# A change to a kernel

A Trainium2 kernel in raw Bass. Each change is traced through the code before it is run; then its result is given, and at the end why.

## The inputs

From the reference program:

~~~python
D_MODEL = 1024
BATCH = 1
SEQ = 256
DEPTH = 4
DEC_BATCH = 8
DEC_SEQ = 8
PAST_LEN = 1024
PAGE_SIZE = 128
N_HEADS = 16
HEAD_DIM = D_MODEL // N_HEADS
D_FF = 2816
RMS_EPS = 1e-6
ROPE_THETA = 10000.0
N_MIXERS = 4
LAYER_PATTERN = ('chunk_mlp', 'swa', 'short_conv', 'nsa')
CM_WIDTH = D_MODEL
CM_CHUNK = 128
CM_GROUPS = 4
SWA_KV_HEADS = 2
SWA_WINDOW = 128
SC_WIDTH = D_MODEL
SC_CONV_W = 3
NSA_KV_HEADS = 2
NSA_CMP_LEN = 32
NSA_CMP_STRIDE = 16
NSA_CMP_HIDDEN = 256
NSA_SEL_LEN = 64
NSA_SEL_TOP = 16
NSA_WINDOW = 128
NSA_Q_BLOCK_PROMPT = 64
NSA_Q_BLOCK_SAMPLE = 1
NEG_INF = -1e30
FORCE_SCORE = 1e9
kernel_name = 'hybrid_chunkmlp_swa_shortconv_nsa_decode_step'
_drawn_inputs = setup_inputs
def setup_inputs(seed: int = 0) -> dict:
    key = jax.random.key(seed)
    ks = iter(jax.random.split(key, 32))
    def nrm(shape, scale):
        return jax.random.normal(next(ks), shape, jnp.float32) * scale
    n_pages = PAST_LEN // PAGE_SIZE
    n_used = DEC_BATCH * n_pages
    n_pool = n_used + n_used // 4
    qd = N_HEADS * HEAD_DIM
    page_table = jax.random.permutation(next(ks), n_pool)[:n_used].reshape(DEC_BATCH, n_pages).astype(jnp.int32)
    return {
        'x_prompt': nrm((BATCH, SEQ, D_MODEL), 1.0),
        'x_sample': nrm((DEC_BATCH, DEC_SEQ, D_MODEL), 1.0),
        'cache_swa_kv': nrm((DEC_BATCH, SWA_WINDOW, 2, SWA_KV_HEADS, HEAD_DIM), 1.0),
        'state_conv': nrm((DEC_BATCH, SC_CONV_W - 1, SC_WIDTH), 1.0),
        'cache_nsa_kv': nrm((n_pool, PAGE_SIZE, 4, NSA_KV_HEADS, HEAD_DIM), 1.0),
        'cache_nsa_win_kv': nrm((DEC_BATCH, NSA_WINDOW, 2, NSA_KV_HEADS, HEAD_DIM), 1.0),
        'page_table': page_table,
        'norm_g': 1.0 + nrm((DEPTH, 3, D_MODEL), 0.05),
        'final_norm_g': 1.0 + nrm((D_MODEL,), 0.05),
        'ffn_in': nrm((DEPTH, 2, D_MODEL, 2 * D_FF), D_MODEL ** -0.5),
        'ffn_out': nrm((DEPTH, 2, D_FF, D_MODEL), D_FF ** -0.5),
        'cm_w_in': nrm((D_MODEL, 2 * CM_WIDTH), D_MODEL ** -0.5),
        'cm_norm_g': 1.0 + nrm((CM_WIDTH,), 0.05),
        'cm_w_s': nrm((CM_GROUPS, CM_CHUNK, CM_CHUNK), CM_CHUNK ** -0.5),
        'cm_b_s': 1.0 + nrm((CM_GROUPS, CM_CHUNK), 0.1),
        'cm_w_out': nrm((CM_WIDTH, D_MODEL), CM_WIDTH ** -0.5),
        'swa_w_qkv': nrm((D_MODEL, qd + 2 * SWA_KV_HEADS * HEAD_DIM), D_MODEL ** -0.5),
        'swa_sinks': nrm((N_HEADS,), 1.0),
        'swa_w_o': nrm((qd, D_MODEL), qd ** -0.5),
        'sc_w_in': nrm((D_MODEL, 3 * SC_WIDTH), D_MODEL ** -0.5),
        'sc_conv_w': nrm((SC_CONV_W, SC_WIDTH), SC_CONV_W ** -0.5),
        'sc_w_out': nrm((SC_WIDTH, D_MODEL), SC_WIDTH ** -0.5),
        'nsa_w_in': nrm((D_MODEL, qd + 6 * NSA_KV_HEADS * HEAD_DIM + 3 * N_HEADS), D_MODEL ** -0.5),
        'nsa_cmp_w1': nrm((2, NSA_CMP_LEN, HEAD_DIM, NSA_CMP_HIDDEN), (NSA_CMP_LEN * HEAD_DIM) ** -0.5),
        'nsa_cmp_pe': nrm((2, NSA_CMP_LEN, HEAD_DIM), 0.5),
        'nsa_cmp_w2': nrm((2, NSA_CMP_HIDDEN, HEAD_DIM), NSA_CMP_HIDDEN ** -0.5),
        'nsa_w_o': nrm((qd, D_MODEL), qd ** -0.5),
    }
def setup_inputs(seed=0):
    import zlib
    import numpy as np
    out = dict(_drawn_inputs(seed))
    spreads = {}
    factors = {}
    for name, (base, spread) in spreads.items():
        noise = np.random.default_rng([zlib.crc32(name.encode()), seed]).standard_normal(out[name].shape)
        drawn = base * np.exp(spread * noise) if base else spread * noise
        out[name] = jnp.asarray(drawn.astype(out[name].dtype))
    for name, factor in factors.items():
        out[name] = (out[name] * factor).astype(out[name].dtype)
    return out
~~~

## The kernel

This version passes the check below. Parts that the changes do not touch are left out, as marked.

~~~python
from contextlib import ExitStack
import numpy as np
import concourse.bass as bass
from concourse import mybir
F32 = mybir.dt.float32
F32R = mybir.dt.float32r
I32 = mybir.dt.int32
ACT = mybir.ActivationFunctionType
ALU = mybir.AluOpType
AX = mybir.AxisListType
P = 128
D = 1024
# ... lines 13 to 15 left out
T = NP_TOK + NS_TOK
NB, NQ = 8, 8
# ... lines 18 to 34 left out
def const_tables():
    c = {}
    eye = np.eye(P, dtype=np.float32)
    c["ident"] = eye
# ... lines 39 to 47 left out
    pos = np.concatenate([np.arange(NP_TOK), np.tile(PAST + np.arange(NQ), NB)]).astype(np.float32)
# ... lines 49 to 59 left out
    c["m_new"] = np.concatenate([np.where((k // NQ == b) & (k % NQ <= s), 0.0, NEG) for b in range(NB)], 1)
# ... lines 61 to 83 left out
def program(nc, A, O, schedule):
    ctx = ExitStack()
    with ctx:
# ... lines 87 to 103 left out
        x_hi = sb("x_hi", [P, KT, T], F32R)
# ... lines 105 to 122 left out
        kcmp_s = sb("kcmp_s", [P, NB, 64])
        pages = sb("page_table", [1, NB * NPAGES], I32)
        vcmp_s = sb("vcmp_s", [64, NB, P])
# ... lines 126 to 129 left out
        sc_prev = sb("sc_prev", [P, KT, 2 * NB])
# ... lines 131 to 135 left out
        bank = [ctx.enter_context(nc.psum_tensor(f"bank{i}", [P, 512], F32)) for i in range(8)]
# ... lines 137 to 158 left out
        def cst(name):
            a, n = COLS[name]
            return const[:, a:a + n]
# ... lines 162 to 172 left out
        std_ready = sem("std_ready")
# ... lines 174 to 257 left out
        def pe_norm(pe, norm):
            pe.wait_ge(ssum_step, 17 * norm + 17)
            if norm:
                pe.wait_ge(std_ready, norm)
            pe.matmul(bank[4][:, 0:T], cst("ones"), ssum[:, :], start=True, stop=True).then_inc(stat_ready, 1)
        def pe_in(pe, st):
            n0, g0, norm = st["n0"], st["g0"], st["norm"]
            def chunk(c, i=0, operand=None):
                one = n0 + c in narrow
                for half in range(1 if one else 2):
                    n, g = n0 + c, g0 + 2 * c + half
                    mm = pe_half(pe, n, half, g, x_hi, x_lo, i=i, step=2, gstep=4, operand=operand if half == 0 else None)
# ... lines 270 to 292 left out
        def act_std(act, norm):
# ... lines 294 to 296 left out
            act.activation(std[:, :], bank[4][:, 0:T], ACT.Sqrt, bias=cst("eps"), scale=1.0 / D).then_inc(std_ready, 1)
        def act_x_hi(act, norm, m):
            act.activation(x_hi[:, bass.ds(m, 1), :], x[:, bass.ds(m, 1), :], ACT.Copy,
# ... lines 300 to 333 left out
        def dve_rstd(dve, norm):
            dve.wait_ge(std_ready, norm + 1)
            dve.reciprocal(rstd[:, :], std[:, :]).then_inc(rstd_ready, 1)
            dve.wait_ge(rstd_ready, norm + 1)
        def dve_x_lo(dve, norm, m):
            dve.scalar_tensor_tensor(out=x_lo[:, bass.ds(m, 1), :], in0=x[:, bass.ds(m, 1), :],
                                     scalar=gains[:, norm, bass.ds(m, 1)], in1=x_hi[:, bass.ds(m, 1), :].bitcast(F32),
# ... lines 341 to 432 left out
        def pe_final(pe):
            pe.wait_ge(ssum_step, 17 * final_norm + 17)
            pe.wait_ge(std_ready, final_norm)
            pe.matmul(bank[4][:, 0:T], cst("ones"), ssum[:, :], start=True, stop=True).then_inc(stat_ready, 1)
# ... lines 437 to 444 left out
        for st in stages:
# ... lines 446 to 517 left out
        def act_cm_in(act, st):
# ... lines 519 to 533 left out
            for c in range(6):
# ... lines 535 to 540 left out
                if c == 4:
                    act.wait_ge(vstat_ready, 1)
                    act.activation(vstd[:, 0:2], bank[7][:, 0:2], ACT.Sqrt, bias=cst("eps"), scale=1.0 / D)
                    act.activation(vstd[0:NS_TOK, 2:3], bank[7][0:NS_TOK, 2:3], ACT.Sqrt, bias=cst("eps")[0:NS_TOK, :], scale=1.0 / D)
                    act.activation(vstd_s[:, :], bank[7][:, NS_TOK:2 * NS_TOK], ACT.Sqrt, bias=cst("eps"), scale=1.0 / D)                        .then_inc(vstd_ready, 1)
# ... lines 546 to 558 left out
        def dve_cm_in(dve, st):
            n0, g0 = st["n0"], st["g0"]
            def scales():
# ... lines 562 to 567 left out
                tri = cst("tri").rearrange("p (a j) -> p a j", a=1).broadcast_to([P, 4, P])
# ... lines 569 to 571 left out
                tri = cst("tri")[0:NS_TOK, 0:NS_TOK].rearrange("p (a j) -> p a j", a=1).broadcast_to([NS_TOK, 4, NS_TOK])
# ... lines 573 to 635 left out
        def pe_cm(pe, st):
            n0, g0, norm = st["n0"], st["g0"], st["norm"]
            def turned(m):
# ... lines 639 to 641 left out
                for c in range(3):
                    w = P if c < 2 else NS_TOK
                    t = pe.transpose(bank[5 + m % 2][0:w, P * c:P * c + P], cm_v[:, m, P * c:P * c + w], cst("ident"))
                t.then_inc(vt_turned, 1)
            def squares():
                pe.wait_ge(vsum_step, 17)
                for c in range(3):
                    w = P if c < 2 else NS_TOK
                    pe.matmul(bank[7][0:w, c:c + 1], vsum[:, P * c:P * c + w], cst("ones")[:, 0:1], start=True, stop=True)
                pe.matmul(bank[7][:, NS_TOK:2 * NS_TOK], cst("ones"), vsum[:, NP_TOK:T], start=True, stop=True).then_inc(vstat_ready, 1)
# ... lines 652 to 661 left out
            for c in range(st["chunks"]):
                for half in range(2):
                    operand = (lambda k: pe.wait_ge(xlo_ready, KT * norm + k + 1)) if c == half == 0 else None
                    pe_half(pe, n0 + c, half, g0 + 2 * c + half, x_hi, x_lo, operand=operand).then_inc(half_used, 1)
# ... lines 666 to 674 left out
        Z_COLS = 2 + NP_TOK + NB * (NQ + 2)
        if "sc" in kinds:
# ... lines 677 to 683 left out
            sc_end = area("sc_end", [P, KT, 2 + 2 * NB])
# ... lines 685 to 723 left out
                for f in range(2):
                    m, g = 2 * (c // 3) + f, g0 + 2 * c + f
                    if c % 3 and m >= 2:
                        dve.wait_ge(z_ready, m - 1)
                    dst = (sc_b[:, m:m + 1, :], sc_c[:, f:f + 1, :], sc_h[:, f:f + 1, :])[c % 3]
                    dve_take3(dve, n0 + c, f, g, dst)
                dve_split(dve, n0 + RAW + c)
                if c % 3 == 0 and c:
                    convolve(2 * (c // 3) - 2)
                    convolve(2 * (c // 3) - 1)
            convolve(KT - 2)
            convolve(KT - 1)
            dve.tensor_copy(sc_end[:, :, 0:2], sc_z[:, :, NP_TOK:NP_TOK + 2]).then_inc(sc_kept, 1)
            dve.tensor_copy(sc_end[:, :, 2:].rearrange("p m (b s) -> p m b s", s=2),
                            sc_z[:, :, 2 + NP_TOK:].rearrange("p m (b s) -> p m b s", s=NQ + 2)[:, :, :, NQ:NQ + 2])\
                .then_inc(sc_kept, 1)
        def pool_sc_in(pool, st):
            pool.wait_ge(sc_landed, 32)
            pool.memset(sc_z[:, :, 0:2], 0.0)
            pool.tensor_copy(sc_z[:, :, 2 + NP_TOK:].rearrange("p m (b s) -> p m b s", s=NQ + 2)[:, :, :, 0:2],
                             sc_prev[:, :, :].rearrange("p m (b s) -> p m b s", s=2)).then_inc(z_clear, 1)
            pool.wait_ge(z_clear, 1)
            def by_sequence(a, s=NQ):
                return a.rearrange("p (b s) -> p b s", s=s)
            def product(m):
                f = m % 2
                pool.wait_ge(evacuated, st["g0"] + 6 * (m // 2) + 5 + f)
                pool.tensor_tensor(sc_z[:, m, 2:2 + NP_TOK], sc_c[:, f, 0:NP_TOK], sc_h[:, f, 0:NP_TOK], ALU.mult)
                pool.tensor_tensor(by_sequence(sc_z[:, m, 2 + NP_TOK:], NQ + 2)[:, :, 2:NQ + 2], by_sequence(sc_c[:, f, NP_TOK:]),
                                   by_sequence(sc_h[:, f, NP_TOK:]), ALU.mult).then_inc(z_ready, 1)
            def gated(m):
                f = m % 2
                cv = sc_cv[:, f, :]
                pool.wait_ge(cv_step, 3 * m + 3)
                if m >= 2:
                    pool.wait_ge(mixer_ready, st["mixer_base"] + m - 1)
                pool.tensor_tensor(sc_y[:, f, 0:NP_TOK], sc_b[:, m, 0:NP_TOK], cv[:, 0:NP_TOK], ALU.mult)
                pool.tensor_tensor(by_sequence(sc_y[:, f, NP_TOK:]), by_sequence(sc_b[:, m, NP_TOK:]),
                                   by_sequence(cv[:, NP_TOK + 2:], NQ + 2)[:, :, 0:NQ], ALU.mult).then_inc(sc_y_ready, 1)
            def remainder(m):
                pool.wait_ge(sc_hi, m + 1)
                pool.tensor_tensor(h_lo[:, m, :], sc_y[:, m % 2, :], h_hi[:, m, :].bitcast(F32), ALU.subtract)\
                    .then_inc(mixer_ready, 1)
            for m in range(0, KT + 2, 2):
                for step, at in ((product, m), (remainder, m - 2), (gated, m)):
                    for f in range(2):
                        if 0 <= at < KT:
                            step(at + f)
        act_primed, dve_primed, pool_primed, pe_primed = [], [], [], []
        if kinds & {"swa", "nsa"}:
            rot_turned = sem("rot_turned")
            rot_sin = sem("rot_sin")
            rot_cos = sem("rot_cos")
            rope_ready = sem("rope_ready")
            rot_s, rot_c = gate_in, up
        n_rope = 0
        for st in stages:
            st["rope"] = n_rope
            n_rope += {"swa_in": 9, "nsa_in": 10}.get(st["kind"], 0)
        def flat1(a):
# ... lines 784 to 790 stand in the diff
                    pe.wait_ge(evacuated, g0 + turns[r][0] + 1)
                    pe.wait_ge(rot_sin, st["rope"] + r + 1)
                    pe.matmul(bank[5 + r % 2][:, 0:T], cst("perm"), flat1(src), start=True, stop=True).then_inc(rot_turned, 1)
            for c in range(st["chunks"]):
                one = n0 + c in narrow
                for half in range(1 if one else 2):
                    operand = (lambda k: pe.wait_ge(xlo_ready, KT * norm + k + 1)) if c == half == 0 else None
                    pe_half(pe, n0 + c, half, g0 + 2 * c + half, x_hi, x_lo, operand=operand).then_inc(half_used, 2 if one else 1)
                if c == 0:
                    pe_norm(pe, norm)
# ... lines 801 to 806 stand in the diff
            def turned(c):
                for r, _, dst in turns_of(turns, c):
                    at = st["rope"] + r
                    dve.wait_ge(rot_turned, at + 1)
                    dve.wait_ge(rope_ready, at + 1)
                    dve.tensor_tensor(rot_s[:, r % 2, :], bank[5 + r % 2][:, 0:T], cst("sin"), ALU.mult).then_inc(rot_sin, 1)
                    dve.wait_ge(rot_sin, at + 3)
                    dve.wait_ge(rot_cos, at + 1)
                    dve.tensor_tensor(flat1(dst), rot_c[:, r % 2, :], rot_s[:, r % 2, :], ALU.add).then_inc(rope_ready, 1)
            dve_rstd(dve, st["norm"])
            for c in range(st["chunks"]):
                one = n0 + c in narrow
                for half in range(1 if one else 2):
                    dve_take3(dve, n0 + c, half, g0 + 2 * c + half, outs[2 * c + half], count=2 if one else 1)
                dve_split(dve, n0 + RAW + c)
                turned(c - 1)
                if between and c in between:
                    between[c]()
            turned(st["chunks"] - 1)
        def pool_turns(pool, st, turns):
            for r, (tile, src, _) in enumerate(turns):
                at = st["rope"] + r
                pool.wait_ge(evacuated, st["g0"] + tile + 1)
                pool.wait_ge(rope_ready, at + 1)
                pool.tensor_tensor(rot_c[:, r % 2, :], flat1(src), cst("cos"), ALU.mult).then_inc(rot_cos, 1)
        def dve_take3(dve, n, half, g, dst, i=0, step=0, gstep=0, count=1):
            dve.wait_ge(half_used, 2 * n + half + 1 + 2 * step * i)
            dve.tensor_tensor(dst, bank[g % BANKS][:, 0:T].rearrange("p (a t) -> p a t", a=1),
                              rstd[:, :].rearrange("p (a t) -> p a t", a=1), ALU.mult).then_inc(evacuated, count)
        def queries(q, t, rows, grp=None):
            return q[:, bass.ds(t, 1), rows].rearrange("p a t -> p (a t)")
        def sample_rows(q, grp, b):
            return q[HD * grp:HD * grp + HD, 0:KT, bass.ds(NP_TOK + NQ * b, NQ)]
        def sample_queries(q, b):
            return q[:, 0:KT, bass.ds(NP_TOK + NQ * b, NQ)].rearrange("p (g t) s -> p g t s", g=1).broadcast_to([P, 2, KT, NQ])
        def rounds(engine, order, steps):
            def run(r, k, now=True, ahead=True):
                for *when, u, names in order:
                    if ahead if when else now:
                        for name in names.split():
                            if name in steps:
                                at = r + 1 if when else r
                                steps[name](PRIME + 3 * at + u + 1, u, at, (k + 1) % 2 if when else k)
            run(-1, 1, now=False)
            with engine.Fori(0, 3) as j:
                for k in range(2):
                    run(2 * j + k, k)
            run(6, 0)
            run(7, 1, ahead=False)
        SWA_ROUND = (
            ("next", 0, "scores mask"), ("next", 1, "scores"), (0, "turn copies"), (1, "turn"), (2, "turn"),
            ("next", 0, "negate"), (0, "values"), ("next", 2, "scores"), (1, "copies"), ("next", 1, "mask"),
            (1, "values"), ("next", 1, "negate"), (2, "copies"), ("next", 2, "mask"),
            (0, "outs"), ("next", 0, "exps"), ("next", 2, "negate"), (0, "remainder"), (1, "outs"),
            ("next", 0, "total"), ("next", 1, "exps"), ("next", 2, "exps"),
            (2, "values"), ("next", 0, "scale"), ("next", 1, "total"), ("next", 2, "total"), (2, "outs"),
            ("next", 1, "scale"), ("next", 2, "scale"), (1, "remainder"), (2, "remainder"))
        KEYS = (2 * P, 4 * P, P + NS_TOK)
        if "swa" in kinds:
            area = Area()
            at_q = area("at_q", [P, KT, T])
            at_kv = area("at_kv", [P, 2, T])
            swa_turns = [(0, at_kv[:, 0:1, :], at_kv[:, 0:1, :])]
            swa_turns += [(2 + t, at_q[:, t:t + 1, :], at_q[:, t:t + 1, :]) for t in range(KT)]
            at_vt = area("at_vt", [P, 2, P])
            at_vs = area("at_vs", [NS_TOK, P])
            at_kc = area("at_kc", [P, NB, P])
            at_vc = area("at_vc", [P, NB, P])
            at_qst = area("at_qst", [P, 3, P])
            at_vst = area("at_vst", [P, P])
            at_p = area("at_p", [P, 3, 512])
            at_pt = area("at_pt", [P, 3, 512])
            at_mx, at_neg, at_esk, at_es, at_sum, at_rec = (area("at_" + n, [P, 3, 2])
                                                            for n in ("mx", "neg", "esk", "es", "sum", "rec"))
            at_snk = area("at_snk", [P, 3, 2])
            at_none = area("at_none", [P, 1])
            at_msk = area("at_msk", [P, P + NS_TOK])
            at_sink = area("at_sink", [P, 17])
            at_sink8 = area("at_sink8", [P, 17])
            turned_bank, out_bank = [bank[5], bank[6], bank[5]], [bank[7], bank[4], bank[7]]
            swa_landed = sem("swa_landed")
            swa_passed = sem("swa_passed")
            v_turned = sem("v_turned")
            vt_ready = sem("vt_ready")
            sink_ready = sem("sink_ready")
            q_staged = sem("q_staged")
            s_ready = sem("s_ready")
            masked = sem("masked")
            at_step = [sem(f"at_step{u}") for u in range(3)]
            vst_staged = sem("vst_staged")
            neg_ready = sem("neg_ready")
            exp_ready = sem("exp_ready")
            p_ready = sem("p_ready")
            p1_ready = [sem(f"p1_ready{u}") for u in range(2)]
            pt_turned = sem("pt_turned")
            pt_copied = sem("pt_copied")
            o_ready = sem("o_ready")
            o_hi = sem("o_hi")
            o_lo = sem("o_lo")
            pool_primed += [q_staged]
            pe_primed += [s_ready, pt_turned, o_ready]
            dve_primed += [masked, neg_ready, p_ready, o_lo]
            act_primed += [exp_ready, pt_copied, o_hi]
        def groups(u):
            return at_p[:, u, 0:KEYS[u]].rearrange("p (g j) -> p g j", g=2)
        def scores_at(u, grp):
            return bank[2 * u + grp][:, 0:P * (u + 1)]
        def sp_swa_load(sp):
            sp.wait_ge(evacuated, swa_st["g0"])
            for dst, name in ((at_kc, "swa_k"), (at_vc, "swa_v")):
                sp.dma_start(dst[:, :, :], A[name]).then_inc(swa_landed, 16)
            sp.dma_start(at_sink[:, :], A["sinks"]).then_inc(swa_landed, 16)
            sp.dma_start(O["swa_passed"], A["swa_old"][:, NQ:P, :]).then_inc(swa_passed, 16)
        def sp_swa_store(sp):
            sp.wait_ge(rope_ready, 2 + swa_st["rope"] + 9)
            sp.dma_start(O["swa_kv"], at_kv[:, :, :]).then_inc(mix_stored["swa"], 16)
        def pe_swa(pe, st):
            def turn_values():
                pe.wait_ge(evacuated, st["g0"] + 2)
                for c in range(3):
# ... lines 927 to 933 stand in the diff
                pe.wait_ge(q_staged, V)
                pe.wait_ge(masked, V - (1, 3, 2)[u])
                out, q = bank[0], at_qst[:, u, :]
                if u < 2:
                    for grp in range(2):
                        rows = slice(HD * grp, HD * grp + HD)
                        mm = pe.matmul(scores_at(u, grp), at_qst[rows, u, :], at_kv[rows, 0, 0:P * (u + 1)], start=True, stop=True)
                else:
                    pe.matmul(out[:, 0:P], q, flat1(at_kc[:, bass.ds(r, 1), :]), start=True, stop=True)
                    mm = pe.matmul(out[:, P:P + NS_TOK], q, at_kv[:, 0, NP_TOK:T], start=True, stop=True)
                mm.then_inc(s_ready, 1)
            def turn(V, u, r, k):
                pe.wait_ge(p_ready, V)
                if u < 2:
                    pe.wait_ge(p1_ready[u], r + 1)
                pe.wait_ge(pt_copied, V - (1, 3, 2)[u])
                out = turned_bank[u]
                if u < 2:
                    for m in range(2 * (u + 1)):
                        tr = pe.transpose(out[:, P * m:P * m + P], at_p[:, u, P * m:P * m + P], cst("ident"))
                else:
                    pe.transpose(out[:, 0:P], at_p[:, u, 0:P], cst("ident"))
                    tr = pe.transpose(out[0:NS_TOK, P:2 * P], at_p[:, u, P:P + NS_TOK], cst("ident"))
                tr.then_inc(pt_turned, 1)
            def values(V, u, r, k):
                pe.wait_ge(pt_copied, V)
                pe.wait_ge(o_lo, V - (1, 2, 2)[u])
                out = out_bank[u][:, 0:P]
                if u < 2:
                    for c in range(u + 1):
                        for grp in range(2):
                            rows, m = slice(HD * grp, HD * grp + HD), (u + 1) * grp + c
                            mm = pe.matmul(out[rows, :], at_vt[:, c, rows], at_pt[:, u, P * m:P * m + P],
                                           start=(c == 0), stop=(c == u))
                else:
                    pe.wait_ge(vst_staged, r + 1)
                    pe.matmul(out, at_vst[:, :], at_pt[:, u, 0:P], start=True, stop=False)
                    mm = pe.matmul(out, at_vs[:, :], at_pt[0:NS_TOK, u, P:2 * P], start=False, stop=True)
                mm.then_inc(o_ready, 1)
            rounds(pe, SWA_ROUND, dict(scores=scores, turn=turn, values=values))
        def act_swa(act, st):
            act_std(act, st["norm"])
            for c in range(3):
                act_split(act, st["n0"] + RAW + c)
            act.wait_ge(v_turned, 1)
            act.activation(at_vt[:, :, :], bank[7][:, 0:2 * P].rearrange("p (c n) -> p c n", c=2), ACT.Copy).then_inc(vt_ready, 1)
            act.activation(at_vs[:, :], bank[7][0:NS_TOK, 2 * P:3 * P], ACT.Copy).then_inc(vt_ready, 1)
            for c in range(3, st["chunks"]):
                act_split(act, st["n0"] + RAW + c)
            def exps(V, u, r, k):
                act.wait_ge(neg_ready, V)
                if u < 2:
                    parts = [groups(u)[:, grp, :] for grp in range(2)]
                else:
                    parts = [at_p[:, u, 0:KEYS[u]]]
                for c, p in enumerate(parts):
                    act.activation(p, p, ACT.Exp, bias=at_neg[:, u, c:c + 1], scale=SCALE, accum_out=at_sum[:, u, c:c + 1])
                w = len(parts)
                act.wait_ge(at_step[u], 3 * r + 1)
# ... lines 993 to 1018 left out
        def dve_swa(dve, st):
            dve_in_turning(dve, st, [at_kv[:, t:t + 1, :] for t in range(2)] + [at_q[:, t:t + 1, :] for t in range(KT)], swa_turns)
# ... lines 1021 to 1025 left out
            def mask(V, u, r, k):
# ... lines 1027 to 1029 left out
                for grp in range(1 + (u < 2)):
                    if u < 2:
                        p, scored, seen = groups(u)[:, grp, :], scores_at(u, grp), cst("m_band")[:, P - P * u:2 * P]
# ... lines 1033 to 1071 left out
        def pool_swa(pool, st):
            pool.wait_ge(evacuated, st["g0"])
            pool.tensor_copy(at_msk[:, 0:P], cst("m_old"))
            pool_turns(pool, st, swa_turns)
# ... lines 1076 to 1078 left out
            def stage_queries(V, u, r, k):
# ... lines 1080 to 1085 left out
                else:
                    pool.wait_ge(masked, V - 3)
                    pool.tensor_tensor(at_qst[:, u, :].rearrange("p (g t s) -> p g t s", g=2, s=NQ), sample_queries(at_q, r),
                                       cst("bd").rearrange("p (g t s) -> p g t s", g=2, s=NQ), ALU.mult)
                    new = cst("m_new").rearrange("p (b k) -> p b k", b=NB)[:, bass.ds(r, 1), :]
# ... lines 1091 to 1100 left out
        if "nsa" in kinds:
# ... lines 1102 to 1143 left out
            nsa_turns = [(t, n_kv[:, t:t + 1, :], n_kv[:, t:t + 1, :]) for t in (2, 4)]
            nsa_turns += [(KT + t, n_q[:, t:t + 1, :], n_qr[:, t:t + 1, :]) for t in range(KT)]
# ... lines 1146 to 1149 left out
            n_sg = r2("n_sg", [P, NB, 3])
            n_vt = [xh(f"n_vt{a}", [P, 2, P]) for a in range(2)]
            n_wk = xh("n_wk", [P, NB, P])
            n_qst = xh("n_qst", [P, 2, 2, P])
            n_wv = xl("n_wv", [P, NB, P])
# ... lines 1155 to 1186 left out
            n_lay_step = sem("n_lay_step")
# ... lines 1188 to 1190 left out
            nmasked = sem("nmasked")
# ... lines 1192 to 1208 left out
            dve_primed += [nmasked, no_lo]
# ... lines 1210 to 1397 left out
            act_gelu_past(act, 6)
            act_gelu_past(act, 7)
            act_keep_past(act, 2, 1)
            act_keep_past(act, 3, 0)
            act_keep_past(act, 3, 1)
        def sp_nsa_load(sp):
            sp.dma_start(O["win_passed"], A["win_old"][:, NQ:P, :]).then_inc(win_passed, 16)
        def sp_nsa_store(sp):
            sp.wait_ge(evacuated, nsa_st["g0"] + nsa_st["groups"])
            sp.dma_start(n_wk[:, :, :], A["win_k"]).then_inc(win_landed, 16)
            sp.dma_start(n_wv[:, :, :], A["win_v"]).then_inc(win_landed, 16)
            sp.wait_ge(nhid_turned, 2)
            with sp.Fori(0, NB // 2) as i:
                for u in range(2):
                    of_round = [sp.value_load(pages[0:1, bass.ds(2 * NPAGES * i + NPAGES * u + r, 1)], min_val=0, max_val=n_pages - 1)
                                for r in range(NPAGES)]
                    sp.wait_ge(no_ready, PRIME + 3 * (u - 1) + 6 * i)
                    for r, pg in enumerate(of_round):
                        sp.dma_start(n_sel[:, u, r:r + 1, :], A["pool_sel"][bass.ds(pg, 1)].rearrange("a p n -> p a n"))\
                            .then_inc(sel_landed[u], 16)
            sp.wait_ge(rope_ready, 2 + nsa_st["rope"] + 10)
            sp.dma_start(O["nsa_kv"], n_kv[:, :, :]).then_inc(mix_stored["nsa"], 16)
        NSA_ROUND = (
            (2, "inverse"), (0, "values"), (2, "exps block_probs importance"), (0, "remainder"), (2, "block_scores"),
            (1, "turn"), (2, "block_mask"), ("next", 0, "scores"), (0, "outs"), (2, "select"),
            ("next", 0, "mask maxima"), (2, "sel_inverse"), ("next", 0, "negate"), (1, "copies values"),
            (2, "sel_exps scale"), ("next", 0, "exps"), (1, "outs"), ("next", 1, "mask"), (2, "copies"),
            (1, "remainder"), ("next", 1, "scores"), (2, "turn"), ("next", 1, "exps"), ("next", 2, "keep"),
            ("next", 1, "maxima"), ("next", 2, "scores"), ("next", 1, "negate"), ("next", 0, "inverse gate scale"),
            ("next", 2, "mask negate"), ("next", 1, "inverse"), (2, "outs"), ("next", 1, "gate scale"),
            ("next", 0, "turn copies"), (2, "remainder values"))
        def pe_nsa(pe, st):
            hid_bank = (bank[7], bank[4])
            def hidden():
                pe.wait_ge(w1_landed, 16)
                pe.wait_ge(pairs_ready, 4)
                pe.wait_ge(std_ready, st["norm"] + 1)
                for kv in range(2):
                    for pp in range(16):
                        pairs = n_pairs[:, kv, :, :].rearrange("p g n -> p (g n)")[:, pp:pp + N_STRIDE * (HROWS - 1) + 1:N_STRIDE]
                        mm = pe.matmul(hid_bank[kv][0:HROWS, 0:256], pairs, w1_new[:, kv, pp, :], start=(pp == 0), stop=(pp == 15))
                    mm.then_inc(nhid_ready, 1)
            def turn_hidden():
                for kv in range(2):
                    pe.wait_ge(nhid_copied, kv + 1)
                    for ht in range(2):
                        tr = pe.transpose(hid_bank[kv][:, 256 + 32 * ht:256 + 32 * ht + HROWS], n_hrow[:, kv, P * ht:P * ht + P],
                                          cst("ident")[0:HROWS, 0:HROWS])
                    tr.then_inc(nhid_turned, 1)
            def lay():
                pe.wait_ge(gates_ready, 1)
                pe.wait_ge(nhid_gelu, 4)
                for c in range(2):
                    pe.transpose(bank[7][:, P * c:P * c + P], n_gates[:, 0, P * c:P * c + P], cst("ident"))
                for k in range(3):
                    pe.matmul(bank[7][:, 320 + NS_TOK * k:320 + NS_TOK * (k + 1)], cst("row_of")[:, P * k:P * k + P],
                              n_gates[:, 0, NP_TOK:T], start=True, stop=True)
                for k in range(4):
                    pe.matmul(bank[7][:, 256:320], w2z[:, 0, k // 2, k % 2, :], n_hid_of(0, k), start=(k == 0), stop=(k == 3))
# ... lines 1457 to 1470 stand in the diff
                pe.wait_ge(nmasked, V - 1)
                if u < 2:
                    if u == 0:
                        pe.wait_ge(sel_kept, PRIME + r)
                    n = P * (u + 1)
                    for a in range(2):
                        for grp in range(2):
                            rows = slice(HD * grp, HD * grp + HD)
                            pe.matmul(bank[grp][:, n * a:n * a + n], n_qst[rows, u, 1, :], n_kv[rows, 2 + 2 * a, 0:n],
                                      start=True, stop=True)
                    pe.matmul(bank[2][:, 0:64], n_qst[:, u, 0, :], n_kcb[:, :], start=True, stop=True).then_inc(ns_ready, 1)
                    return
                plain, turned = n_qss[:, 0, :], n_qss[:, 1, :]
                pe.wait_ge(win_landed, 32)
                pe.matmul(bank[2][:, 0:64], turned, n_kv[:, 2, NP_TOK:T], start=True, stop=True)
                pe.matmul(bank[2][:, 64:128], turned, n_kv[:, 4, NP_TOK:T], start=True, stop=True)
                pe.matmul(bank[2][:, 128:256], turned, one(n_wk, r), start=True, stop=True)
                pe.matmul(bank[2][:, 256:256 + N_CMP_S], plain,
                          kcmp_s[:, bass.ds(r, 1), 0:N_CMP_S].rearrange("p a n -> p (a n)"), start=True, stop=True)
                pe.wait_ge(sel_landed[k], 8 * NPAGES * (r - k + 2))
                for a in range(2):
                    mm = pe.matmul(bank[a][:, :], turned, n_sel[:, k, 4 * a:4 * a + 4, 0:P], start=True, stop=True)
                mm.then_inc(ns_ready, 1)
            def importance(V, u, r, k):
# ... lines 1495 to 1501 stand in the diff
                if u < 2:
                    for a in range(2):
                        for m in range(2 * (u + 1)):
                            pe.transpose(bank[(3, 5)[a]][:, P * m:P * m + P], n_p[:, u, 512 * a + P * m:512 * a + P * m + P], ident)
                    pe.transpose(bank[6][0:64, 0:P], n_p[:, u, 1024:1088], ident).then_inc(npt_turned, 1)
                    return
                for m in range(NPAGES):
                    pe.transpose(bank[(3, 5)[m // 4]][:, P * (m % 4):P * (m % 4) + P], n_ps[:, P * m:P * m + P], ident)
                for m, (at, n) in enumerate(((1152, P), (1088, 64), (1024, 64), (1280, N_CMP_S))):
# ... lines 1511 to 1516 stand in the diff
                if u < 2:
                    pe.matmul(out, n_vcb[:, :], n_pt[0:64, 1024:1152], start=True, stop=False)
                    for a in range(2):
                        for c in range(u + 1):
                            for grp in range(2):
                                rows, m = slice(HD * grp, HD * grp + HD), (u + 1) * grp + c
                                mm = pe.matmul(out[rows, :], n_vt[a][:, c, rows], n_pt[:, 512 * a + P * m:512 * a + P * m + P],
                                               start=False, stop=(a == 1 and c == u))
                    mm.then_inc(no_ready, 1)
                    return
                pe.wait_ge(nv_staged, r + 1)
                terms = [(n_sel[:, k, m, P:2 * P], n_pts[:, P * m:P * m + P]) for m in range(NPAGES)]
                terms += [(n_vst[:, :], n_pts[:, 1024:1152]), (n_vs[1][:, :], n_pts[0:64, 1152:1280]),
                          (n_vs[0][:, :], n_pts[0:64, 1280:1408]), (n_vcst[0:N_CMP_S, :], n_pts[0:N_CMP_S, 1408:1536])]
                for m, (v, p) in enumerate(terms):
                    for grp in range(2):
                        rows = slice(HD * grp, HD * grp + HD)
                        mm = pe.matmul(out[rows, rows], v[:, rows], p[:, rows], start=(m == 0), stop=(m == len(terms) - 1))
                mm.then_inc(no_ready, 1)
            rounds(pe, NSA_ROUND, dict(scores=scores, importance=importance, turn=turn, values=values))
        def n_groups(u, a):
            return n_p[:, u, 512 * a:512 * a + 2 * P * (u + 1)].rearrange("p (g j) -> p g j", g=2)
        def n_hid_of(kv, k):
            return n_hid[:, kv, k // 2, 64 * (k % 2):64 * (k % 2) + 64]
        def one(a, t):
            return a[:, bass.ds(t, 1), :].rearrange("p a n -> p (a n)")
        def act_nsa(act, st):
            act.wait_ge(evacuated, st["g0"])
            act.dma_start(w1_new[:, :, :, :], A["cmp_w1"]).then_inc(w1_landed, 16)
            act_std(act, st["norm"])
            for c in range(4):
                act_split(act, st["n0"] + RAW + c)
            act.wait_ge(evacuated, st["g0"] + KT)
            act.activation(n_gates[:, :, :], n_gates[:, :, :], ACT.Sigmoid).then_inc(gates_ready, 1)
            hid_bank = (bank[7], bank[4])
            for kv in range(2):
                act.wait_ge(nhid_ready, kv + 1)
                act.activation(n_hrow[:, kv, :], hid_bank[kv][0:HROWS, 0:256], ACT.Copy).then_inc(nhid_copied, 1)
            act_split(act, st["n0"] + RAW + 4)
            act.wait_ge(hid_clear, 1)
            for kv in range(2):
                for ht in range(2):
                    act.wait_ge(nhid_turned, kv + 1)
                    for grp in range(2):
                        g_op = act.activation(n_hid_of(kv, 2 * ht + grp)[:, 32 * grp:32 * grp + N_CMP_P],
                                              hid_bank[kv][:, 256 + 32 * ht + 16 * grp:256 + 32 * ht + 16 * grp + N_CMP_P],
                                              ACT.Gelu_apprx_tanh, bias=cmp_bias[:, kv, ht:ht + 1])
                    g_op.then_inc(nhid_gelu, 1)
            for c in range(5, 8):
                act_split(act, st["n0"] + RAW + c)
            act.wait_ge(nv_turned, 1)
            act.wait_ge(evacuated, st["g0"] + st["groups"])
            for a in range(2):
                act.activation(n_vt[a][:, :, :], bank[5 + a][:, 0:2 * P].rearrange("p (c n) -> p c n", c=2), ACT.Copy).then_inc(nv_ready, 1)
                act.activation(n_vs[a][:, :], bank[5 + a][0:NS_TOK, 2 * P:3 * P], ACT.Copy).then_inc(nv_ready, 1)
            def exp_of(p, u, col):
                return act.activation(p, p, ACT.Exp, bias=n_neg[:, u, col:col + 1], scale=SCALE, accum_out=n_sum[:, u, col:col + 1])
            def exps(V, u, r, k):
                act.wait_ge(nneg_ready, V - PRIME)
# ... lines 1576 to 1617 left out
        def dve_nsa(dve, st):
# ... lines 1619 to 1624 left out
            def lay():
# ... lines 1626 to 1628 left out
                dve.tensor_scalar(n_gt[:, 0, 0:16], bank[7][:, 0:16], cst("any_cmp"), None, ALU.mult).then_inc(n_lay_step, 1)
                dve.tensor_copy(n_kcb[:, :], bank[7][:, 256:320]).then_inc(n_lay_step, 1)
                dve.tensor_copy(n_vcb[:, :], bank[4][0:64, 0:P]).then_inc(n_lay_step, 1)
                dve.tensor_tensor(n_srow[:, :, :], bank[7][:, 320:512].rearrange("p (k t) -> p k t", k=3),
                                  cst("tok_of").rearrange("p (k t) -> p k t", k=1).broadcast_to([P, 3, NS_TOK]), ALU.mult)\
                    .then_inc(n_lay_step, 1)
                dve.wait_ge(n_lay_step, 4)
                dve.tensor_reduce(n_sg[:, :, :], n_srow[:, :, :].rearrange("p k (b s) -> p b k s", s=NQ), AX.X, ALU.add)\
                    .then_inc(n_lay_step, 1)
            dve_in_turning(dve, st, [n_kv[:, t:t + 1, :] for t in range(6)] + [n_gates[:, :, :], None]
                           + [n_q[:, t:t + 1, :] for t in range(KT)], nsa_turns, between={1: pair_up, 6: lay})
            dve.wait_ge(evacuated, st["g0"] + st["groups"])
            dve.wait_ge(n_lay_step, 5)
# ... lines 1642 to 1644 left out
            def mask(V, u, r, k):
                dve.wait_ge(npt_turned, V - 3)
                dve.wait_ge(ns_ready, V)
                if u == 2:
                    m = cst("m_new").rearrange("p (b k) -> p b k", b=NB)[:, bass.ds(r, 1), :].broadcast_to([P, 2, NS_TOK])
                    new = n_ps[:, 1024:1152].rearrange("p (a k) -> p a k", a=2)
                    dve.tensor_tensor(new, bank[2][:, 0:128].rearrange("p (a k) -> p a k", a=2), m, ALU.add).then_inc(n_step[u], 1)
                    dve.tensor_tensor_reduce(n_ps[:, 1280:1280 + N_CMP_S], bank[2][:, 256:256 + N_CMP_S], cst("m_band")[:, 2 * P:2 * P + N_CMP_S],
# ... lines 1653 to 1657 left out
                    dve.tensor_tensor_reduce(n_ps[:, 1152:1280], bank[2][:, 128:256], cst("m_old"), 1.0, n_new[:, 1:2],
                                             ALU.add, ALU.max, n_mx[:, u, 2:3]).then_inc(nmasked, 1)
                    return
                n = P * (u + 1)
                seen = cst("m_cmp")[:, 8 - 8 * u:40 - 8 * u].rearrange("p (g n) -> p g n", g=1).broadcast_to([P, 2, 32])
                dve.tensor_tensor(n_p[:, u, 1024:1088].rearrange("p (g n) -> p g n", g=2),
                                  bank[2][:, 0:64].rearrange("p (g n) -> p g n", g=2), seen, ALU.add).then_inc(n_step[u], 1)
                for grp in range(2):
                    for a in range(2):
                        band = cst("m_band")[:, 2 * P:4 * P] if u and not a else cst("m_band")[:, P - P * u:2 * P]
                        m = dve.tensor_tensor_reduce(n_groups(u, a)[:, grp, :], bank[grp][:, n * a:n * a + n], band, 1.0, LOWEST,
                                                     ALU.add, ALU.max, n_mx[:, u, 2 * a + 2 + grp:2 * a + 3 + grp])
                m.then_inc(nmasked, 1)
# ... lines 1671 to 1675 left out
            def negate(V, u, r, k):
                dve.wait_ge(nmasked, V)
# ... lines 1678 to 1726 left out
            def block_mask(V, u, r, k):
# ... lines 1728 to 1730 left out
                dve.scalar_tensor_tensor(out=n_hit[:, 0:14], in0=n_imp[:, 0:14], scalar=n_low[:, :], in1=cst("blk_no")[:, 1:15],
# ... lines 1732 to 1735 left out
                dve.tensor_scalar(n_blk[:, :], cst("blk_no"), n_drop[:, :], NEG, ALU.is_equal, ALU.mult).then_inc(n_step[u], 1)
# ... lines 1737 to 1759 left out
        def pool_nsa(pool, st):
            pool.wait_ge(evacuated, st["g0"])
            pool.memset(n_hid[:, :, :, :], 0.0).then_inc(hid_clear, 1)
            pool_turns(pool, st, nsa_turns)
            pool.wait_ge(evacuated, st["g0"] + st["groups"])
            pool.wait_ge(rope_ready, 2 + st["rope"] + 10)
            def stage_queries(V, u, r, k):
# ... lines 1767 to 1772 left out
                for a, q in enumerate((n_q, n_qr)):
                    staged = pool.tensor_tensor(
                        n_qss[:, a, :].rearrange("p (g t s) -> p g t s", g=2, s=NQ), sample_queries(q, r),
                        cst("bd").rearrange("p (g t s) -> p g t s", g=2, s=NQ), ALU.mult)
# ... lines 1777 to 1810 left out
        def _(sp):
# ... lines 1812 to 1842 left out
        def _(pe):
# ... lines 1844 to 1852 left out
        def _(act):
# ... lines 1854 to 1874 left out
        def _(dve):
# ... lines 1876 to 1888 left out
        def _(pool):
# ... lines 1890 to 1909 left out
def lay_out(inputs, schedule):
# ... lines 1911 to 1947 left out
    for b in range(NB):
        ws_s[NQ * b:NQ * b + NQ, :, NQ * b:NQ * b + NQ] = v["cm_w_s"][:, :NQ, :NQ].transpose(2, 0, 1)
    ins["ws_s_t"] = ws_s
    bs = np.concatenate([v["cm_b_s"], v["cm_b_s"]] + [v["cm_b_s"][:, :NQ]] * NB, 1)
    ins["bs"] = np.ascontiguousarray(np.broadcast_to(bs[None], (P,) + bs.shape))
    ins["conv_w"] = np.ascontiguousarray(v["sc_conv_w"].reshape(3, KT, P).transpose(2, 0, 1))
    ins["conv_prev"] = feature_major(v["state_conv"].reshape(2 * NB, D))
    for name, cache in (("swa", v["cache_swa_kv"]), ("win", v["cache_nsa_win_kv"])):
        kv = cache.reshape(NB, P, 2, P)
        ins[name + "_k"] = np.ascontiguousarray(kv[:, :, 0].transpose(2, 0, 1))
        ins[name + "_v"] = np.ascontiguousarray(kv[:, :, 1].transpose(1, 0, 2))
        ins[name + "_old"] = np.ascontiguousarray(cache.reshape(NB, P, 2 * P))
# ... lines 1960 to 1975 left out
OUTS = {
    "y_t": (P, KT, T), "cm_v": (P, KT, NS_TOK), "conv_end": (P, KT, 2 + 2 * NB), "swa_kv": (P, 2, T),
    "swa_passed": (NB, P - NQ, 2 * P), "nsa_kv": (P, 6, T), "win_passed": (NB, P - NQ, 2 * P),
}
def assemble(got):
# ... lines 1981 to 1983 left out
    out = [y[:NP_TOK].reshape(1, NP_TOK, D), y[NP_TOK:].reshape(NB, NQ, D),
           rows(got["cm_v"]).reshape(NB, NQ, D)]
    swa = rows(got["swa_kv"])
    out.append(swa[NP_TOK - P:NP_TOK].reshape(1, P, 2, 2, HD))
    out.append(np.concatenate([got["swa_passed"], swa[NP_TOK:].reshape(NB, NQ, 2 * P)], 1).reshape(NB, P, 2, 2, HD))
    end = rows(got["conv_end"])
    out += [end[0:2].reshape(1, 2, D), end[2:].reshape(NB, 2, D)]
    nsa = rows(got["nsa_kv"])
    out += [nsa[:NP_TOK, :4 * P].reshape(1, NP_TOK, 4, 2, HD), nsa[NP_TOK:, :4 * P].reshape(NB, NQ, 4, 2, HD)]
    win = nsa[:, 4 * P:]
    out.append(win[NP_TOK - P:NP_TOK].reshape(1, P, 2, 2, HD))
    out.append(np.concatenate([got["win_passed"], win[NP_TOK:].reshape(NB, NQ, 2 * P)], 1).reshape(NB, P, 2, 2, HD))
# ... lines 1996 to 2006 left out
~~~

## The check

Each version is built for the chip and then run in the instruction-level simulator with its race detector on. The run must end, and the outputs must be finite and agree with the reference within bounds. A version can fail by a data race, a semaphore race, a deadlock, NaN or inf, wrong values, a read of memory that it has not written, or a refusal by the build. The simulator fills memory that was never written with NaN and refuses most reads of bytes that still belong to an earlier tile. The race detector takes semaphore waits and drains, with what follows from them, as order. Queue order serves between TensorE's matmuls and transposes, except in the row-tile case below; on another engine it does not order a compute instruction's write after an earlier compute instruction's read, whatever the distance. It also counts as data races, when nothing orders them, two engines on one PSUM bank and 32-partition quadrant, reads included; two matmuls from different row tiles of one tiling mode into one bank and quadrant; and two Pool instructions in which different Q7 cores both read or both write the same 16 partitions, the cores being counted from each operand's start partition. A wait on an engine's compute instruction covers its earlier compute instructions. Most reads of SBUF or PSUM bytes last written under another tensor's name are refused, padding included.

## Change 1, to the kernel above

~~~diff
--- before.py
+++ after.py
@@ -784,7 +784,10 @@
             return a.rearrange("p a n -> p (a n)")
         def turns_of(turns, c):
             return [(r, src, dst) for r, (tile, src, dst) in enumerate(turns) if tile // 2 == c]
-        def pe_in_turning(pe, st, turns, between=None):
+        def keep_clock(pe, out, count):
+            for _ in range(count):
+                pe.matmul(out[:, 0:P], cst("ident"), cst("ident"), start=True, stop=True)
+        def pe_in_turning(pe, st, turns, between=None, fill=None):
             n0, g0, norm = st["n0"], st["g0"], st["norm"]
             def turn(c):
                 for r, src, _ in turns_of(turns, c):
@@ -801,6 +804,8 @@
                 turn(c - 1)
                 if between and c in between:
                     between[c]()
+            if fill:
+                fill(9)
             turn(st["chunks"] - 1)
         def dve_in_turning(dve, st, outs, turns, between=None):
             n0, g0 = st["n0"], st["g0"]
@@ -927,7 +932,11 @@
                     w = P if c < 2 else NS_TOK
                     tr = pe.transpose(bank[7][0:w, P * c:P * c + P], at_kv[:, 1, P * c:P * c + w], cst("ident"))
                 tr.then_inc(v_turned, 1)
-            pe_in_turning(pe, st, swa_turns, between={1: turn_values})
+            def fill(count):
+                pe.wait_ge(std_ready, st["norm"] + 1)
+                keep_clock(pe, bank[4], count)
+            pe_in_turning(pe, st, swa_turns, between={1: turn_values}, fill=fill)
+            fill(9)
             pe.wait_ge(swa_landed, 48)
             pe.wait_ge(vt_ready, 2)
             def scores(V, u, r, k):
@@ -1457,14 +1466,18 @@
                 for k in range(4):
                     mm = pe.matmul(bank[4][0:64, 0:P], n_hid_of(1, k), w2z[:, 1, k // 2, k % 2, :], start=(k == 0), stop=(k == 3))
                 mm.then_inc(n_laid, 1)
-            pe_in_turning(pe, st, nsa_turns, between={3: hidden, 4: turn_hidden, 5: lay})
+            def fill(count):
+                pe.wait_ge(n_lay_step, 5)
+                keep_clock(pe, bank[4], count)
+            pe_in_turning(pe, st, nsa_turns, between={3: hidden, 4: turn_hidden, 5: lay}, fill=fill)
+            fill(5)
             pe.wait_ge(rot_sin, 2 + st["rope"] + 10)
             for a in range(2):
                 for c in range(3):
                     w = P if c < 2 else NS_TOK
                     tr = pe.transpose(bank[5 + a][0:w, P * c:P * c + P], n_kv[:, 3 + 2 * a, P * c:P * c + w], cst("ident"))
             tr.then_inc(nv_turned, 1)
-            pe.wait_ge(n_lay_step, 5)
+            fill(5)
             pe.wait_ge(nv_ready, 4)
             def scores(V, u, r, k):
                 pe.wait_ge(nq_staged, V)
@@ -1495,7 +1508,13 @@
                 pe.wait_ge(pc_ready, r + 1)
                 pe.matmul(bank[4][:, 0:N_CMP_S], cst("sum_r"), n_ps[:, 1280:1280 + N_CMP_S], start=True, stop=True)\
                     .then_inc(imp_ready, 1)
+            def last_fill(V, u, r, count):
+                if isinstance(r, int) and r == NB - 1:
+                    pe.wait_ge(nmasked, V + 2 - u)
+                    keep_clock(pe, bank[2], count)
             def turn(V, u, r, k):
+                if u == 2:
+                    last_fill(V, u, r, 1)
                 pe.wait_ge(np_ready[u], r + 1)
                 pe.wait_ge(npt_copied, V - 1)
                 ident = cst("ident")
@@ -1511,6 +1530,8 @@
                     tr = pe.transpose(bank[6][0:n, P * m:P * m + P], n_ps[:, at:at + n], ident)
                 tr.then_inc(npt_turned, 1)
             def values(V, u, r, k):
+                if u:
+                    last_fill(V, u, r, (0, 5, 7)[u])
                 pe.wait_ge(npt_copied, V)
                 pe.wait_ge(no_lo, V - 1)
                 out = bank[7][:, 0:P]
~~~

### Trace

1. Hunks in order.
 - Hunk 1 adds `keep_clock(pe, out, count)`: `count` matmuls of `cst("ident")` by `cst("ident")` into `out[:, 0:P]`. `pe_in_turning` gains a parameter `fill=None`.
 - Hunk 2 calls `fill(9)` after the chunk loop and before `turn(st["chunks"] - 1)`.
 - Hunk 3 (swa) defines a `fill` that waits `std_ready` at `norm + 1` and writes bank 4. It runs 9 times inside and 9 after.
 - Hunk 4 (nsa) defines a `fill` that waits `n_lay_step` at 5 and writes bank 4. It runs 9, 5 and 5 times, and the standalone wait is folded into it.
 - Hunk 5 adds `last_fill`: a wait on `nmasked` at `V + 2 - u`, then bank 2. `turn` calls it for u = 2 with count 1.
 - Hunk 6 calls it from `values` with count 5 for u = 1 and 7 for u = 2.

2. Is the new matmul legal? Both operands are the [128, 128] constant `ident`, already the identity operand of full transposes. `cst("ones")` and `cst("perm")` come from the same `const` tensor and already serve as stationary operands. The output is 128 fp32 columns, 512 bytes, inside one 2 KiB bank. K = 128 uses all rows, so it is no small row tile. No new bytes are read; `const` was loaded before `pe_norm` used it. The result is the identity matrix, which is finite.

3. Does a filler disturb accumulation state? With `start=True` it clears the has-written bits of the whole bank over four quadrants, then sets its own columns. The PSUM page of the Trainium skill says an open group in that bank would then lose its sum. So no group may be open in bank 4 or bank 2 at a filler. In swa, bank 4's only earlier group is the one-shot `pe_norm` matmul. In nsa, bank 4's groups are `hidden` kv = 1 and the `w2z` chain, both stopped in full before `fill`. In the rounds, every printed bank 2 matmul has `start=True, stop=True`. Each call falls between whole groups, since `last_fill` stands at the head of `turn` and `values`.

4. swa, bank 4: who else touches it? `pe_norm` writes it after chunk 0. ACT reads it in `act.activation(std[:, :], bank[4][:, 0:T], ACT.Sqrt, ...).then_inc(std_ready, 1)`. With norm = n the wait is for n + 1, and `pe_norm` itself waited for n, so only this stage's Sqrt completes it. `dve_rstd` reads `std` in SBUF. The read is therefore over before the first filler. `act_std` is the first call in `act_swa` and the statistics matmul is already queued, so the wait ends.

5. After swa's second `fill(9)`, `out_bank[1]` is bank 4. `values` for u = 1 writes it with `start=(c == 0)` later on the same PE queue. DVE or ACT can read it only after `o_ready`. TensorE write against TensorE write is served by queue order, and these are K = 128 matmuls, so no row-tile pair appears. Whether half-groups can land in bank 4 depends on `BANKS`, whose definition is left out. `pe_norm` writes bank 4 between chunks of the same stage, which is how the printed code treats it.

6. nsa: can the earlier wait on `n_lay_step` 5 deadlock? PE now stops for it before `turn(7)`. Tiles are 6 kv, the gates, None and 8 q, giving 8 chunks. DVE runs `lay` at `between[6]`, after `turned(5)`. That needs `rot_turned` for tiles 10 and 11, r = 4 and 5, and PE issued these at c = 6. The head of DVE's `lay` is left out, but its operands in banks 7 and 4 come from PE `lay` at c = 5, ending with `then_inc(n_laid, 1)`. DVE has not yet reached `turned(6)` or `turned(7)`, so nothing printed there asks for PE's `turn(7)`. `dve_take3` for chunk 6 needs chunk 6's `half_used`, already queued. Pool's `rot_cos` for r = 5 needs evacuation and `rope_ready` only. DVE reaches step 5 and PE goes on.

7. nsa, bank 4 readers. ACT copies `hid_bank[1]` into `n_hrow`; PE waited `nhid_copied` 2 in `turn_hidden`. ACT's Gelu reads columns 256 and up; `lay` waited `nhid_gelu` 4. DVE copies `bank[4][0:64, 0:P]` into `n_vcb` as a step before 4, and step 5 comes after DVE's own wait for 4. All three closed before the first filler. `importance` rewrites bank 4 later on PE and increments `imp_ready` only then.

8. The second and third nsa fills repeat a met wait. Between them the transposes go to banks 5 and 6, guarded as before by `rot_sin`. The removed wait stood before the rounds; PE still passes the same count earlier, so its cover is kept.

9. When does `last_fill` act? `rounds` gives r = 2j + k inside `Fori`, a loop expression, so `isinstance(r, int)` is false there. `run(-1, 1, now=False)` gives integer 0. `run(6, 0)` gives 6 for current entries and 7 for "next" ones. The only "next" entry with a PE `turn` is u = 0, which `if u == 2` rejects; no "next" entry names `values`. In `run(7, ...)`, r = 7: `values` u = 1, then `turn` u = 2, then `values` u = 2. The tuple `(0, 5, 7)[u]` gives 5 and 7.

10. Semaphore value. V = PRIME + 3*7 + u + 1. For u = 1 the wait is for PRIME + 23 + 1 = PRIME + 24; for u = 2 it is for PRIME + 24. `mask` adds one per call, 24 calls above the priming, and `negate` waits `nmasked` at the same V. The target is exactly the last mask (r = 7, u = 2), so no later increment can stand in for it.

11. Is that mask free to finish? It sits in `("next", 2, "mask negate")` of run 6. It needs `npt_turned` at PRIME + 21, from `turn` u = 2, r = 6, and `ns_ready` at PRIME + 24, from `scores` u = 2, r = 7. PE issues both in run 6, so no wait points forward to run 7.

12. Bank 2 readers at that point. Mask u = 2 reads 0:128, 256 onward, and 128:256 in the instruction that increments `nmasked`; a wait on it covers earlier DVE work. Could the unseen `keep` read bank 2? Its printed consumer is `pe.wait_ge(sel_kept, PRIME + r)` before u = 0 scores, but only for u == 0, while `scores` for every u rewrites bank 2 behind `nmasked` V - 1. The body is left out; the mask already takes all of bank 2's written ranges, and banks 0 and 1 remain for `keep`. By then PE has also passed `importance` r = 7 on `pc_ready` 8. Nothing printed reads bank 2 later, and no scores remain. The following stage reaches the bank through the same PE queue.

13. Names: `keep_clock` is defined before both stage functions, each `fill` is local, and other callers would get `None`.

14. Weighing. No fault follows from the printed lines. The riskiest new access is the bank 2 filler of round 7, beside DVE's mask. It is closed by `pe.wait_ge(nmasked, V + 2 - u)`, which lands on the last mask for both u. Next is bank 4 before `turn(7)` in nsa, closed by `pe.wait_ge(n_lay_step, 5)`. The residue is an unseen reader of bank 2 in the omitted steps. The forecast is that the version should pass.

Verdict before the run: it passes the check (chance of passing: 93 in 100).

### Result

The version passed the check. It also gave the right result on a Trainium2 chip.

## Why change 1 passed

A near version read memory that it had not written, or went out of bounds:

~~~text
RuntimeError: Attempt to read data for sbuf tensor x_hi_53 (id: 10) accessed memory that's potentially conflicting with
  - n_vt0_150 (line 157, 
~~~

From that version to this one:

~~~diff
--- before.py
+++ after.py
@@ -787,5 +787,5 @@
         def keep_clock(pe, out, count):
             for _ in range(count):
-                pe.matmul(out[:, 0:2 * P], x_hi[:, 0, 0:P], x_hi[:, 0, 0:2 * P], start=True, stop=True)
+                pe.matmul(out[:, 0:P], cst("ident"), cst("ident"), start=True, stop=True)
         def pe_in_turning(pe, st, turns, between=None, fill=None):
             n0, g0, norm = st["n0"], st["g0"], st["norm"]
@@ -806,5 +806,5 @@
                     between[c]()
             if fill:
-                fill(16)
+                fill(9)
             turn(st["chunks"] - 1)
         def dve_in_turning(dve, st, outs, turns, between=None):
@@ -937,5 +937,5 @@
                 keep_clock(pe, bank[4], count)
             pe_in_turning(pe, st, swa_turns, between={1: turn_values}, fill=fill)
-            fill(16)
+            fill(9)
             pe.wait_ge(swa_landed, 48)
             pe.wait_ge(vt_ready, 2)
@@ -1471,5 +1471,5 @@
                 keep_clock(pe, bank[4], count)
             pe_in_turning(pe, st, nsa_turns, between={3: hidden, 4: turn_hidden, 5: lay}, fill=fill)
-            fill(8)
+            fill(5)
             pe.wait_ge(rot_sin, 2 + st["rope"] + 10)
             for a in range(2):
@@ -1478,5 +1478,5 @@
                     tr = pe.transpose(bank[5 + a][0:w, P * c:P * c + P], n_kv[:, 3 + 2 * a, P * c:P * c + w], cst("ident"))
             tr.then_inc(nv_turned, 1)
-            fill(8)
+            fill(5)
             pe.wait_ge(nv_ready, 4)
             def scores(V, u, r, k):
@@ -1515,5 +1515,5 @@
             def turn(V, u, r, k):
                 if u == 2:
-                    last_fill(V, u, r, 2)
+                    last_fill(V, u, r, 1)
                 pe.wait_ge(np_ready[u], r + 1)
                 pe.wait_ge(npt_copied, V - 1)
@@ -1532,5 +1532,5 @@
             def values(V, u, r, k):
                 if u:
-                    last_fill(V, u, r, (0, 8, 14)[u])
+                    last_fill(V, u, r, (0, 5, 7)[u])
                 pe.wait_ge(npt_copied, V)
                 pe.wait_ge(no_lo, V - 1)
~~~

The easiest place to break is the operand of `keep_clock`, since its fillers run after the nsa stage has begun to reuse other buffers. Both operands here are `cst("ident")`, a constant that the printed stage transposes also read, so no tensor laid over old storage is touched. The near version read `x_hi[:, 0, 0:P]` and `x_hi[:, 0, 0:2 * P]`. Its message names `x_hi_53` against `n_vt0_150`, which is built by `xh(f"n_vt{a}", [P, 2, P])` over those bytes. ACT writes it behind `act.wait_ge(nv_turned, 1)`, so the filler after `tr.then_inc(nv_turned, 1)` is the likely one met. The deciding rule comes from the check's text and the message: most reads of bytes last written under another tensor's name are refused.

On the output side, the last fillers overwrite bank 2. `pe.wait_ge(nmasked, V + 2 - u)` comes to PRIME + 24 for both u = 1 and u = 2 at r = 7, the last mask, so DVE's printed reads are over. Bank 4 in nsa is held by `pe.wait_ge(n_lay_step, 5)`, and in swa by `std_ready` at `norm + 1`. The PSUM page's clearing of a whole bank does no harm, because the fillers fall between closed groups. The near version on a chip: not run.

The trace in hindsight. The forecast was right. Step 2 decided the operand side by naming `const` and its earlier uses; step 10 decided bank 2 and step 7 bank 4. Recounted: the wait is PRIME + 24 for u = 1 and u = 2, mask's `npt_turned` need is PRIME + 21, and tiles 10 and 11 are r = 4 and 5. No access is judged wrongly, but step 3's list of bank 4's nsa groups and step 7's list of its readers are incomplete: `turn_hidden`'s kv = 1 transposes write bank 4, and `pe_norm` writes it in nsa too and ACT's Sqrt reads it, which `pe.wait_ge(std_ready, st["norm"] + 1)` in `hidden` closes before any filler. Step 5 rested on the left-out `BANKS`, step 6 on the left-out head of DVE's `lay`, and step 12 guessed that `keep` uses banks 0 and 1. The pass settles those doubts for the simulator's detector; the chip result was also right. The trace never mentioned that `x_hi` storage is reused by `n_vt0`, the alternative operand's danger.

To carry over. When filler matmuls are added whose results are discarded, check their input operands as closely as their output bank: at every call site the bytes must still belong to the tensor named, and the bank's last reader must be covered by a wait.
